# A change to a kernel

A Trainium2 kernel in Tile for eight cores. Each change is traced through the code before it is run; then its result is given, and at the end why.

## The inputs

From the reference program:

~~~python
D_MODEL = 1024
BATCH = 1
SEQ = 256
DEPTH = 1
HEAD_DIM = D_MODEL // 16
N_FOX_HEADS = 8
N_MOBA_HEADS = 8
FOX_WIDTH = N_FOX_HEADS * HEAD_DIM
MOBA_WIDTH = N_MOBA_HEADS * HEAD_DIM
IN_COLS = 3 * FOX_WIDTH + N_FOX_HEADS + 3 * MOBA_WIDTH + 2 * D_MODEL
Q_BLOCK = 128
MOBA_BLOCK = 256
MOBA_TOPK = 3
MOBA_Q_CHUNK = 32
PEER_HEADS = 8
PEER_N_KEYS = 128
PEER_N_EXPERTS = PEER_N_KEYS * PEER_N_KEYS
PEER_TOPK = 16
PEER_QUERY_DIM = 256
PEER_HALF = PEER_QUERY_DIM // 2
PEER_TOKEN_CHUNK = 128
EPS = 1e-6
NEG = -1e30
kernel_name = "hybrid_fox_moba_peer_adaln_block"
_drawn_inputs = setup_float32
def setup_float32(seed: int = 0) -> dict:
    key = jax.random.key(0)
    ks = jax.random.split(key, 20)
    D = D_MODEL
    nrm = lambda k, shape, s: jax.random.normal(k, shape, jnp.float32) * s
    return {
        "x": nrm(ks[0], (BATCH, SEQ, D), 1.0),
        "c": nrm(ks[1], (BATCH, D), 1.0),
        "w_ada": nrm(ks[2], (DEPTH, D, 6 * D), D ** -0.5),
        "b_ada": nrm(ks[3], (DEPTH, 6 * D), 0.02),
        "norm1_g": 1.0 + nrm(ks[4], (DEPTH, D), 0.05),
        "w_in": nrm(ks[5], (DEPTH, D, IN_COLS), D ** -0.5),
        "b_fgate": jnp.linspace(1.0, 4.0, N_FOX_HEADS, dtype=jnp.float32)[None, :] + nrm(ks[6], (DEPTH, N_FOX_HEADS), 0.1),
        "fox_q_g": 1.0 + nrm(ks[7], (DEPTH, HEAD_DIM), 0.05),
        "fox_k_g": 1.0 + nrm(ks[8], (DEPTH, HEAD_DIM), 0.05),
        "moba_q_g": 1.0 + nrm(ks[9], (DEPTH, HEAD_DIM), 0.05),
        "moba_k_g": 1.0 + nrm(ks[10], (DEPTH, HEAD_DIM), 0.05),
        "w_up_fox": nrm(ks[11], (DEPTH, FOX_WIDTH, D), FOX_WIDTH ** -0.5),
        "w_up_moba": nrm(ks[12], (DEPTH, MOBA_WIDTH, D), MOBA_WIDTH ** -0.5),
        "w_out": nrm(ks[13], (DEPTH, D, D), D ** -0.5),
        "norm2_g": 1.0 + nrm(ks[14], (DEPTH, D), 0.05),
        "w_peer_q": nrm(ks[15], (DEPTH, D, PEER_HEADS * PEER_QUERY_DIM), D ** -0.5),
        "peer_sub_keys": nrm(ks[16], (DEPTH, PEER_HEADS, 2, PEER_N_KEYS, PEER_HALF), PEER_HALF ** -0.5),
        "peer_u": nrm(ks[17], (DEPTH, PEER_N_EXPERTS, D), D ** -0.5),
        "peer_v": nrm(ks[18], (DEPTH, PEER_N_EXPERTS, D), (PEER_HEADS * PEER_TOPK) ** -0.5),
    }
def setup_float32(seed=0):
    import zlib
    import numpy as np
    out = dict(_drawn_inputs(seed))
    spreads = {}
    factors = {'b_ada': 3.555,
     'norm1_g': 3.81,
     'fox_q_g': 8.0,
     'fox_k_g': 8.0,
     'moba_q_g': 8.0,
     'moba_k_g': 8.0,
     'norm2_g': 7.963}
    for name, (base, spread) in spreads.items():
        noise = np.random.default_rng([zlib.crc32(name.encode()), seed]).standard_normal(out[name].shape)
        drawn = base * np.exp(spread * noise) if base else spread * noise
        out[name] = jnp.asarray(drawn.astype(out[name].dtype))
    for name, factor in factors.items():
        out[name] = (out[name] * factor).astype(out[name].dtype)
    return out
def setup_inputs():
    return {k: jnp.asarray(v).astype(jnp.bfloat16) for k, v in setup_float32(0).items()}
~~~

## The kernel

This version passes the check below.

~~~python
import concourse.bass as bass
from concourse import mybir
F32 = mybir.dt.float32
BF = mybir.dt.bfloat16
U32 = mybir.dt.uint32
AL = mybir.AluOpType
ACT = mybir.ActivationFunctionType
AX = mybir.AxisListType
GROUPS = [list(range(8))]
ALL = ("core_a", "core_b", "hbm")
def input_shard_spec():
    return {
        "c": (None, ALL),
        "w_ada": (None, ALL, None),
        "w_up_fox": (None, None, ALL),
        "w_up_moba": (None, None, ALL),
        "w_out": (None, ALL, None),
        "w_peer_q": (None, None, ALL),
        "peer_sub_keys": (None, ALL, None, None, None),
        "peer_u": (None, ALL, None),
        "peer_v": (None, ALL, None),
    }
def kernel(tc, ins, outs):
    nc = tc.nc
    V, S, P, T = nc.vector, nc.scalar, nc.gpsimd, nc.tensor
    mm = T.matmul
    def exchange(dst, src, pat, kind):
        with tc.collective(replica_groups=GROUPS, shared_outs=[dst], sems=1) as cc:
            (r,) = cc.sems
            inc = cc.remote_dma_broadcast_einops(dst, src, remote_sem=r, **{kind: pat})
            cc.wait_inc(r, inc, acquire=[dst])
    def gather(dst, src):
        exchange(dst, src, "R p f -> S p R f", "repeat")
    def alltoall(dst, src):
        exchange(dst, src, "R p S f -> S p R f", "rearrange")
    def dep(later, earlier, sync=True):
        cls = mybir.DependencyClass.Sync if sync else mybir.DependencyClass.NoSync
        tc.add_manual_dep(later.ins, earlier.ins.name, mybir.DependencyInfo(cls, mybir.DependencyReason.DATA),
                          reason="order")
    with tc.sbuf_pool(name="sb", bufs=1) as sb, tc.psum_pool(name="ps", bufs=6) as psp, \
            tc.psum_pool(name="pr", bufs=2) as psr:
        shared = {"xn": "s0", "ga": "s0", "wa2": "s2", "wt": "s2", "wa1": "s3", "gs0": "s3", "xT": "s4", "gs1": "s4",
                  "sq": "s5", "h2": "s5", "hh": "s6", "oa0": "s6", "hl": "s7", "oa1": "s7", "wg": "s8", "ob0": "s8",
                  "wi": "s9", "ob1": "s9", "ya": "s10", "yo_s": "s10", "xo_s": "s11", "yo_r": "s11"}
        def tile(name, shape, dt=F32):
            return sb.tile(shape, dt, name=name, tag=shared.get(name, name))
        def bank(name, dt=F32, pool=psp):
            n = 512 if dt == F32 else 1024
            return pool.tile([128, n], dt, name=name, tag="bank")
        last_act = [S.preload_act_table_set("natural_log_exp_and_others")]
        def act(*a, **k):
            i = S.activation(*a, **k)
            dep(i, last_act[0], sync=False)
            return i
        def switch(name, prev):
            i = S.preload_act_table_set(name)
            dep(i, prev, sync=False)
            last_act[0] = i
            return i
        win = ins["w_in"][0]
        cc_ = tile("cc", [128, 1], BF)
        S.dma_start(out=cc_[:], in_=ins["c"][0].rearrange("(p o) -> p o", o=1))
        xT = tile("xT", [128, 8, 256], BF)
        nc.sync.dma_start_transpose(out=xT[:], in_=ins["x"][0])
        wa1 = tile("wa1", [128, 2048], BF)
        nc.sync.dma_start(out=wa1[:], in_=ins["w_ada"][0, :, 0:2048])
        pid = nc.sync.partition_id()
        pidv = V.partition_id()
        vec = tile("vec", [72, 128], BF)
        V.memset(vec[64:72, :], 0.0)
        S.dma_start(out=vec[0:8, :], in_=ins["norm1_g"][0].rearrange("(k p) -> k p", p=128))
        S.dma_start(out=vec[8:16, :], in_=ins["norm2_g"][0].rearrange("(k p) -> k p", p=128))
        S.dma_start(out=vec[16:64, :], in_=ins["b_ada"][0].rearrange("(k p) -> k p", p=128))
        for row, lo, nm in ((64, 0, "fox_q_g"), (64, 64, "moba_q_g"), (65, 0, "fox_k_g"), (65, 64, "moba_k_g")):
            S.dma_start(out=vec[row:row + 1, lo:lo + 64], in_=ins[nm][:, :])
        brow = tile("brow", [128, 8], BF)
        V.memset(brow[:], 0.0)
        S.dma_start(out=brow[0:1, :], in_=ins["b_fgate"][:, :])
        wi = tile("wi", [128, 8, 392], BF)
        def load_wi(j, o):
            return nc.sync.dma_start(out=wi[:, :, j * 64:(j + 1) * 64],
                                     in_=win[:, bass.ds(pid * 64 + o, 64)].rearrange("(k p) c -> p k c", p=128))
        for j, o in enumerate((0, 1544, 512)):
            load_wi(j, o)
        ones_b = tile("ones_b", [128, 128], BF)
        V.memset(ones_b[:], 1.0)
        ident = tile("ident", [128, 128], BF)
        P.affine_select(out=ident[:], in_=ones_b[:], pattern=[[1, 128]], base=0, channel_multiplier=-1,
                        compare_op=AL.is_equal, fill=0.0)
        eps = tile("eps", [128, 1])
        V.memset(eps[:], 1e-6)
        bones = tile("bones", [128, 128])
        V.memset(bones[:], 0.0)
        V.memset(bones[0:64, 0:64], 1.0)
        V.memset(bones[64:128, 64:128], 1.0)
        ones_f = tile("ones_f", [128, 128])
        P.memset(ones_f[:], 1.0)
        identf = tile("identf", [128, 128])
        P.affine_select(out=identf[:], in_=ones_f[:], pattern=[[1, 128]], base=0, channel_multiplier=-1,
                        compare_op=AL.is_equal, fill=0.0)
        tri = tile("tri", [128, 256])
        P.memset(tri[:, 128:256], 1.0)
        P.affine_select(out=tri[:, 0:128], in_=ones_f[:], pattern=[[1, 128]], base=0, channel_multiplier=-1,
                        compare_op=AL.is_ge, fill=0.0)
        negm = tile("negm", [128, 128], BF)
        zer = tile("zer", [128, 128])
        P.memset(zer[:], 0.0)
        P.affine_select(out=negm[:], in_=zer[:], pattern=[[-1, 128]], base=0, channel_multiplier=1,
                        compare_op=AL.is_ge, fill=-1e30)
        slopes = tile("slopes", [128, 8])
        for r in range(8):
            P.memset(slopes[:, r:r + 1], 8.0 * 2.0 ** -(r + 1))
        alib = tile("alib", [128, 256], BF)
        kpos = tile("kpos", [1, 256])
        P.iota(kpos[:], pattern=[[1, 256]], base=0, channel_multiplier=0, allow_small_or_imprecise_dtypes=True)
        P.memset(alib[:], 0.0)
        iota = tile("iota", [128, 128, 16], BF)
        iok = tile("iok", [128, 16, 16], BF)
        P.iota(iota[:], pattern=[[1, 128], [0, 16]], base=0, channel_multiplier=0, allow_small_or_imprecise_dtypes=True)
        P.iota(iok[:], pattern=[[0, 16], [1, 16]], base=0, channel_multiplier=0, allow_small_or_imprecise_dtypes=True)
        ec = tile("ec", [128, 1])
        act(ec[:], cc_[:], ACT.Exp, scale=-1.0)
        V.tensor_scalar_add(ec[:], ec[:], 1.0)
        V.reciprocal(ec[:], ec[:])
        V.tensor_tensor(ec[:], ec[:], cc_[:], AL.mult)
        sc = tile("sc", [128, 2], BF)
        V.tensor_copy(sc[:, 0:1], ec[:])
        V.tensor_tensor(sc[:, 1:2], ec[:], sc[:, 0:1], AL.subtract)
        def modulation(name, w, n):
            pm = bank(f"pm{name}")
            for j in range(n):
                i_ = mm(pm[:, 2 * j:2 * j + 2], w[:, j * 128:(j + 1) * 128], sc[:], start=(j == 0), stop=(j == n - 1))
            mp = tile(f"mp{name}", [128, n])
            V.tensor_reduce(mp[:], pm[:, 0:2 * n].rearrange("p (j two) -> p j two", two=2), AX.X, AL.add)
            mg = tile(f"mg{name}", [128, 8, n])
            gather(mg[:], mp[:])
            m = tile(f"m{name}", [128, n])
            V.tensor_reduce(m[:], mg[:].rearrange("p r j -> p j r"), AX.X, AL.add)
            return m, i_
        m1, mod_mm = modulation("1", wa1, 16)
        for j, o in ((3, 2056), (4, 1024), (5, 2568)):
            i_ = load_wi(j, o)
            if j == 3:
                dep(i_, mod_mm)
        nc.sync.dma_start(out=wi[:, :, 384:392], in_=win[:, 1536:1544].rearrange("(k p) c -> p k c", p=128))
        sq = tile("sq", [128, 2, 8, 128], BF)
        xv = xT[:].rearrange("p k (b t) -> p b k t", b=2)
        V.tensor_tensor(sq[:, 0], xv[:, 0], xv[:, 0], AL.mult)
        act(sq[:, 1], xv[:, 1], ACT.Square)
        rst = tile("rst", [128, 2, 128])
        xn = tile("xn", [128, 2, 8, 128])
        for b in range(2):
            ps = bank(f"ssq{b}")
            for k in range(8):
                mm(ps[:, 0:128], ones_b[:], sq[:, b, k, :], start=(k == 0), stop=(k == 7))
            act(rst[:, b], ps[:, 0:128], ACT.Ln, scale=1.0 / 1024, bias=eps[:])
            act(rst[:, b], rst[:, b], ACT.Exp, scale=-0.5)
        V.tensor_tensor(xn[:, 0], xv[:, 0], rst[:, 0].unsqueeze(1).to_broadcast([128, 8, 128]), AL.mult)
        P.tensor_tensor(xn[:, 1], xv[:, 1], rst[:, 1].unsqueeze(1).to_broadcast([128, 8, 128]), AL.mult)
        pvt = bank("pvt", BF)
        T.transpose(pvt[:, 0:72], vec[:], ident[0:72, 0:72])
        vt = tile("vt", [128, 72])
        V.tensor_copy(vt[:], pvt[:, 0:72])
        gg = tile("gg", [128, 1])
        V.tensor_tensor(gg[:], vt[:, 64:65], vt[:, 65:66], AL.mult)
        bvt = vt[:, 16:64]
        a1 = tile("a1", [128, 8])
        V.tensor_tensor(a1[:], m1[:, 8:16], bvt[:, 8:16], AL.add)
        V.scalar_tensor_tensor(a1[:], a1[:], 1.0, vt[:, 0:8], AL.add, AL.mult)
        sh1 = tile("sh1", [128, 8])
        bhl = tile("bhl", [128, 8, 2], BF)
        V.tensor_tensor(sh1[:], m1[:, 0:8], bvt[:, 0:8], AL.add)
        V.tensor_copy(bhl[:, :, 0], sh1[:])
        V.tensor_tensor(bhl[:, :, 1], sh1[:], bhl[:, :, 0], AL.subtract)
        hh = tile("hh", [128, 2, 8, 128], BF)
        hl = tile("hl", [128, 2, 8, 128], BF)
        for b in range(2):
            for k in range(8):
                act(hh[:, b, k, :], xn[:, b, k, :], ACT.Copy, scale=a1[:, k:k + 1])
                V.scalar_tensor_tensor(hl[:, b, k, :], xn[:, b, k, :], a1[:, k:k + 1], hh[:, b, k, :], AL.mult, AL.subtract)
        uT = tile("uT", [128, 8, 2048], BF)
        def load_u(i):
            return nc.sync.dma_start_transpose(out=uT[:, :, i * 256:(i + 1) * 256],
                                               in_=ins["peer_u"][0, i * 256:(i + 1) * 256, :])
        for i in range(3):
            load_u(i)
        kT = tile("kT", [128, 256], BF)
        nc.sync.dma_start_transpose(out=kT[:].unsqueeze(1), in_=ins["peer_sub_keys"][0, 0].rearrange("a n c -> (a n) c"))
        wg = tile("wg", [128, 8, 2, 128], BF)
        for j in range(2):
            nc.sync.dma_start(out=wg[:, :, j, :],
                              in_=win[:, bass.ds(pid * 128 + 3080 + j * 1024, 128)].rearrange("(k p) c -> p k c", p=128))
        wup = tile("wup", [128, 8, 128], BF)
        nc.sync.dma_start(out=wup[0:64], in_=ins["w_up_fox"][0].rearrange("(h p) c -> p h c", p=64))
        nc.sync.dma_start(out=wup[64:128], in_=ins["w_up_moba"][0].rearrange("(h p) c -> p h c", p=64))
        wo = tile("wo", [128, 1024], BF)
        wq = tile("wq", [128, 8, 256], BF)
        wa2 = tile("wa2", [128, 4096], BF)
        vv = tile("vv", [128, 16, 1024], BF)
        def load_v(i, src="peer_v"):
            return nc.sync.dma_start(out=vv[:, 2 * i:2 * i + 2, :],
                                     in_=ins[src][0, i * 256:(i + 1) * 256, :].rearrange("(a p) d -> p a d", p=128))
        bcol = tile("bcol", [128, 3])
        fbias = tile("fbias", [128, 8])
        pbias = bank("pbias")
        for j in range(2):
            for k in range(8):
                mm(pbias[:, 2 * j:2 * j + 2], wi[:, k, j * 128:(j + 1) * 128], bhl[:, k, :],
                   start=(j == 0 and k == 0), stop=(j == 1 and k == 7))
        V.tensor_reduce(bcol[:, 0:2], pbias[:, 0:4].rearrange("p (j two) -> p j two", two=2), AX.X, AL.add)
        def value_bias():
            pvb = bank("pvb")
            for k in range(8):
                mm(pvb[:, 0:2], wi[:, k, 256:384], bhl[:, k, :], start=(k == 0), stop=False)
            for c in range(2):
                for k in range(8):
                    mm(pvb[:, 16:24], bhl[:, k, c:c + 1].to_broadcast([128, 128]), wi[:, k, 384:392], start=False, stop=False)
            mm(pvb[:, 16:24], ones_b[:], brow[:], start=False, stop=True)
            V.tensor_reduce(bcol[:, 2:3], pvb[:, 0:2], AX.X, AL.add)
            V.tensor_copy(fbias[:], pvb[:, 16:24])
        qkn = tile("qkn", [128, 2, 256])
        qkb = tile("qkb", [128, 2, 256])
        sqk = tile("sqk", [128, 2, 256])
        rqk = tile("rqk", [128, 2, 256])
        vs = tile("vs", [128, 2, 128], BF)
        fz = tile("fz", [128, 2])
        fa = tile("fa", [128, 2])
        lf = tile("lf", [128, 2])
        def project(b):
            pz = bank(f"pz{b}")
            for k in range(8):
                for j in range(2):
                    mm(pz[:, j * 128:(j + 1) * 128], wi[:, k, j * 128:(j + 1) * 128], hh[:, b, k, :],
                       start=(k == 0 and j == 0), stop=False)
            for k in range(8):
                for j in range(2):
                    mm(pz[:, j * 128:(j + 1) * 128], wi[:, k, j * 128:(j + 1) * 128], hl[:, b, k, :],
                       start=False, stop=(k == 7 and j == 1))
            for j in range(2):
                act(sqk[:, b, j * 128:(j + 1) * 128], pz[:, j * 128:(j + 1) * 128], ACT.Square, bias=bcol[:, j:j + 1])
            V.tensor_scalar(qkb[:, b, 0:128], pz[:, 0:128], bcol[:, 0:1], gg[:, 0:1], AL.add, AL.mult)
            V.tensor_scalar(qkb[:, b, 128:256], pz[:, 128:256], bcol[:, 1:2], None, AL.add)
            pn = bank(f"pn{b}")
            mm(pn[:, 0:256], bones[:], sqk[:, b], start=True, stop=True)
            act(rqk[:, b], pn[:, 0:256], ACT.Ln, scale=1.0 / 64, bias=eps[:])
            act(rqk[:, b], rqk[:, b], ACT.Exp, scale=-0.5)
            if b == 0:
                value_bias()
            pv = bank(f"pv{b}")
            for k in range(8):
                mm(pv[:, 0:136], hh[:, b, k, :], wi[:, k, 256:392], start=(k == 0), stop=False)
            for k in range(8):
                mm(pv[:, 128:136], hl[:, b, k, :], wi[:, k, 384:392], start=False, stop=(k == 7))
            o = slice(b, b + 1)
            V.tensor_tensor(fz[:, o], pv[:, bass.ds(pidv + 128, 1)], fbias[:, bass.ds(pidv, 1)], AL.add)
            V.scalar_tensor_tensor(fa[:, o], fz[:, o], -1.0, fz[:, o], AL.mult, AL.min)
            act(fa[:, o], fa[:, o], ACT.Exp)
            act(fa[:, o], fa[:, o], ACT.Ln, bias=1.0)
            V.tensor_scalar(fz[:, o], fz[:, o], 0.0, None, AL.min)
            V.tensor_tensor(lf[:, o], fa[:, o], fz[:, o], AL.subtract)
            V.tensor_scalar(lf[:, o], lf[:, o], 8.0, None, AL.mult)
            V.tensor_tensor(qkn[:, b], qkb[:, b], rqk[:, b], AL.mult)
            V.tensor_copy(vs[:, b], pv[:, 0:128])
        pb = tile("pb", [128, 2, 384], BF)
        pe = tile("pe", [128, 2, 384])
        pt = tile("pt", [128, 2, 384], BF)
        y_own = tile("y_own", [128, 2, 128], BF)
        ya = tile("ya", [128, 2, 8, 128], BF)
        rz = tile("rz", [128, 2, 2])
        def scores(q):
            c0, n = ((0, 128), (128, 256))[q]
            pss = [bank(f"s{q}{h}")[:, 0:n] for h in range(2)]
            mm(pss[1], ones_b[:], alib[:, 0:n], start=True, stop=False)
            mm(pss[0], lf[:, 0:1].to_broadcast([128, 128]), tri[:, 0:n], start=True, stop=False)
            if q:
                mm(pss[0][:, 128:256], lf[:, 1:2].to_broadcast([128, 128]), tri[:, 0:128], start=False, stop=False)
            mx = tile(f"mx{q}", [128, 2])
            for h in range(2):
                mm(pss[h][:, n - 128:n], ident[:], negm[:], start=False, stop=False)
            for h in range(2):
                r_ = slice(64 * h, 64 * h + 64)
                for kb in range(q + 1):
                    mm(pss[h][:, kb * 128:(kb + 1) * 128], qkn[r_, q, 0:128], qkn[r_, kb, 128:256],
                       start=False, stop=(kb == q))
                V.tensor_reduce(mx[:, h:h + 1], pss[h], AX.X, AL.max)
            nm = tile(f"nm{q}", [128, 2])
            V.tensor_scalar(nm[:], mx[:], -0.125, None, AL.mult)
            zs = tile(f"zs{q}", [128, 2])
            for h in range(2):
                act(pe[:, h, c0:c0 + n], pss[h], ACT.Exp, scale=0.125, bias=nm[:, h:h + 1],
                    accum_out=zs[:, h:h + 1])
            V.reciprocal(rz[:, q], zs[:])
            for h in range(2):
                V.tensor_scalar(pb[:, h, c0:c0 + n], pe[:, h, c0:c0 + n], rz[:, q, h:h + 1], None, AL.mult)
        def values(q):
            c0, n = ((0, 128), (128, 256))[q]
            ptp = bank(f"ptp{q}", BF)
            ptv = ptp[:, 0:2 * n].rearrange("p (h c) -> p h c", h=2)
            for h in range(2):
                for c in range(0, n, 128):
                    T.transpose(ptv[:, h, c:c + 128], pb[:, h, c0 + c:c0 + c + 128], ident[:])
            V.tensor_copy(pt[:, 0, c0:c0 + n], ptv[:, 0, :])
            S.copy(pt[:, 1, c0:c0 + n], ptv[:, 1, :])
            py = bank(f"py{q}")
            for h in range(2):
                r_ = slice(64 * h, 64 * h + 64)
                for kb in range(q + 1):
                    mm(py[r_, 0:128], vs[:, kb, r_], pt[:, h, c0 + kb * 128:c0 + (kb + 1) * 128],
                       start=(kb == 0), stop=(kb == q))
            i_ = V.tensor_scalar(y_own[:, q], py[:, 0:128], bcol[:, 2:3], None, AL.add)
            gather(ya[:, q], y_own[:, q])
            return i_
        def transpose_u(e):
            pu_ = bank(f"ut{e}", BF)
            for k in range(8):
                T.transpose(pu_[:, k * 128:(k + 1) * 128], vv[:, e, k * 128:(k + 1) * 128], ident[:])
            S.copy(uT[:, :, e * 128:(e + 1) * 128], pu_[:].rearrange("p (k c) -> p k c", k=8))
        sg = tile("sg", [128, 2, 256])
        gb = tile("gb", [128, 2])
        def gate_bias():
            pgb = bank("pgb")
            for j in range(2):
                for k in range(8):
                    mm(pgb[:, 2 * j:2 * j + 2], wg[:, k, j, :], bhl[:, k, :], start=(j == 0 and k == 0), stop=(j == 1 and k == 7))
            V.tensor_reduce(gb[:], pgb[:, 0:4].rearrange("p (j two) -> p j two", two=2), AX.X, AL.add)
        def gates(b):
            pg = bank(f"pg{b}")
            for j in range(2):
                for k in range(8):
                    mm(pg[:, j * 128:(j + 1) * 128], wg[:, k, j, :], hh[:, b, k, :], start=(j == 0 and k == 0),
                       stop=(j == 1 and k == 7))
            for j in range(2):
                V.tensor_scalar(sg[:, b, j * 128:(j + 1) * 128], pg[:, j * 128:(j + 1) * 128], gb[:, j:j + 1], -40.0,
                                AL.add, AL.max)
            act(sg[:, b], sg[:, b], ACT.Exp, scale=-1.0)
            act(sg[:, b], sg[:, b], ACT.Ln, bias=1.0)
            act(sg[:, b], sg[:, b], ACT.Exp, scale=-1.0)
        mxa = tile("mxa", [128, 2, 256])
        mix = tile("mix", [128, 2, 128], BF)
        xo_s = tile("xo_s", [128, 2, 8, 8, 16], BF)
        xo_r = tile("xo_r", [128, 2, 8, 128], BF)
        x2 = tile("x2", [128, 2, 8, 16])
        x2d = tile("x2d", [128, 2, 8, 16])
        sq2 = tile("sq2", [128, 2, 8, 16], BF)
        rs2 = tile("rs2", [128, 2, 16])
        xa2 = tile("xa2", [128, 2, 8, 16])
        h2o = tile("h2o", [128, 2, 8, 16], BF)
        h2 = tile("h2", [128, 2, 8, 128], BF)
        h2v = h2[:].rearrange("p b r (k t) -> p b k r t", k=8)
        def bc(ap):
            return ap.unsqueeze(2).to_broadcast([128, 8, 16])
        def sum_over_cores(name, rec):
            pr_ = bank(name)
            for r in range(8):
                i_ = mm(pr_[:, 0:128], ident[:], rec[:, r, :], start=(r == 0), stop=(r == 7))
            return pr_[:, 0:128], i_
        first_up = []
        def mixer(b):
            for j in range(2):
                pu = bank(f"pu{b}{j}")
                for h in range(8):
                    i_ = mm(pu[:, 0:128], wup[64 * j:64 * j + 64, h, :], ya[64 * j:64 * j + 64, b, h, :],
                            start=(h == 0), stop=(h == 7))
                first_up.append(i_)
                V.tensor_tensor(mxa[:, b, j * 128:(j + 1) * 128], sg[:, b, j * 128:(j + 1) * 128], pu[:, 0:128], AL.mult)
            V.tensor_tensor(mix[:, b], mxa[:, b, 0:128], mxa[:, b, 128:256], AL.add)
            for g in range(2):
                po = bank(f"xo{b}{g}")
                for i in range(4):
                    d = 4 * g + i
                    mm(po[:, i * 128:(i + 1) * 128], wo[:, d * 128:(d + 1) * 128], mix[:, b], start=True, stop=True)
                (V.tensor_copy if g else S.copy)(xo_s[:, b, :, 4 * g:4 * g + 4, :].rearrange("p s i t -> p i s t"),
                                                 po[:].rearrange("p (i s t) -> p i s t", i=4, s=8))
            alltoall(xo_r[:, b], xo_s[:, b].rearrange("p s i t -> p s (i t)"))
        def second_norm(b):
            red, first = sum_over_cores(f"xor{b}", xo_r[:, b])
            V.tensor_tensor(x2[:, b], red.rearrange("p (k t) -> p k t", k=8), bc(gate1), AL.mult)
            V.tensor_tensor(x2[:, b], x2[:, b], xo[:, b], AL.add)
            act(sq2[:, b], x2[:, b], ACT.Square)
            ps2 = bank(f"ssq2{b}")
            for k in range(8):
                mm(ps2[:, 0:16], ones_b[:], sq2[:, b, k, :], start=(k == 0), stop=(k == 7))
            act(rs2[:, b], ps2[:, 0:16], ACT.Ln, scale=1.0 / 1024, bias=eps[:])
            last_ln = act(rs2[:, b], rs2[:, b], ACT.Exp, scale=-0.5)
            V.tensor_tensor(xa2[:, b], x2[:, b], bc(a2[:]), AL.mult)
            V.tensor_tensor(xa2[:, b], xa2[:, b], rs2[:, b].unsqueeze(1).to_broadcast([128, 8, 16]), AL.mult)
            V.tensor_tensor(h2o[:, b], xa2[:, b], bc(shift2), AL.add)
            gather(h2[:, b], h2o[:, b].rearrange("p k t -> p (k t)"))
            return last_ln, first
        V.tensor_scalar(alib[0:1, :], kpos[:], slopes[0:1, bass.ds(pidv, 1)], None, AL.mult)
        xo = tile("xo", [128, 2, 8, 16])
        for b in range(2):
            V.tensor_copy(xo[:, b], xT[:, :, bass.ds(pidv * 16 + b * 128, 16)])
        project(0)
        project(1)
        scores(0)
        y_sent = values(0)
        dep(nc.sync.dma_start(out=wo[:], in_=ins["w_out"][0]), y_sent)
        nc.sync.dma_start(out=wa2[:], in_=ins["w_ada"][0, :, 2048:6144])
        scores(1)
        gate_bias()
        gates(0)
        y_sent = values(1)
        mixer(0)
        m2, _ = modulation("2", wa2, 32)
        V.tensor_tensor(m2[:], m2[:], bvt[:, 16:48], AL.add)
        gate1, shift2, scale2, gate2 = (m2[:, 8 * i:8 * i + 8] for i in range(4))
        a2 = tile("a2", [128, 8])
        V.scalar_tensor_tensor(a2[:], scale2, 1.0, vt[:, 8:16], AL.add, AL.mult)
        g2c = tile("g2c", [128, 1])
        V.tensor_copy(g2c[:], m2[:, bass.ds(pidv + 24, 1)])
        gates(1)
        dep(load_v(3, "peer_u"), first_up[0])
        nc.sync.dma_start(out=wq[:], in_=ins["w_peer_q"][0].rearrange("(k p) c -> p k c", p=128))
        mixer(1)
        dep(load_v(4, "peer_u"), first_up[2])
        transpose_u(6)
        transpose_u(7)
        _, first = second_norm(0)
        dep(load_v(5, "peer_u"), first)
        last_ln, first = second_norm(1)
        dep(load_v(6, "peer_u"), first)
        load_v(7, "peer_u")
        switch("gelu_apprx_tanh_and_others", last_ln)
        for b in range(2):
            alltoall(x2d[:, b], x2[:, b])
        for e in range(8, 12):
            transpose_u(e)
        qT = tile("qT", [128, 2, 256], BF)
        st = tile("st", [128, 2, 2, 16])
        it = tile("it", [128, 2, 2, 16], U32)
        itb = tile("itb", [128, 2, 2, 16], BF)
        tv = tile("tv", [128, 2, 16])
        tp = tile("tp", [128, 2, 16], U32)
        pkk = tile("pkk", [128, 2, 3, 16])
        cand = tile("cand", [128, 2, 16, 16])
        gz = tile("gz", [128, 2])
        nv = tile("nv", [128, 2])
        gx = tile("gx", [128, 2, 16])
        gd = tile("gd", [128, 2, 16])
        pab = tile("pab", [128, 2, 2, 16], U32)
        pabf = tile("pabf", [128, 2, 2, 16], BF)
        oh = tile("oh", [128, 2, 2, 16, 16], BF)
        pkT = tile("pkT", [16, 2, 3, 128], BF)
        pr = tile("pr", [128, 2, 3, 16], BF)
        def queries(b):
            p_ = bank(f"pqq{b}")
            for half in range(2):
                for k in range(8):
                    mm(p_[:, half * 128:(half + 1) * 128], wq[:, k, half * 128:(half + 1) * 128], h2v[:, b, k],
                       start=(k == 0), stop=(k == 7))
            S.copy(qT[:, :, b * 128:(b + 1) * 128], p_[:, 0:256].rearrange("p (h t) -> p h t", h=2))
            psc = bank(f"psc{b}", pool=psr)
            for half in range(2):
                mm(psc[:, half * 128:(half + 1) * 128], qT[:, half, b * 128:(b + 1) * 128],
                   kT[:, half * 128:(half + 1) * 128], start=True, stop=True)
            return psc
        def route_halves(b, psc):
            for half in range(2):
                o = psc[:, half * 128:(half + 1) * 128]
                w = tile(f"w{b}{half}", [128, 128])
                V.max(st[:, b, half, 0:8], o)
                V.match_replace(w[:], st[:, b, half, 0:8], o, -3e38)
                V.max(st[:, b, half, 8:16], w[:])
                V.max_index(it[:, b, half, 0:8], st[:, b, half, 0:8], o)
                V.max_index(it[:, b, half, 8:16], st[:, b, half, 8:16], w[:])
        def route(b):
            V.tensor_tensor(cand[:, b], st[:, b, 0, :].unsqueeze(2).to_broadcast([128, 16, 16]),
                            st[:, b, 1, :].unsqueeze(1).to_broadcast([128, 16, 16]), AL.add)
            V.tensor_copy(itb[:, b], it[:, b])
            cv_ = cand[:, b].rearrange("p a c -> p (a c)")
            w = tile(f"wc{b}", [128, 256])
            V.max(tv[:, b, 0:8], cv_)
            V.match_replace(w[:], tv[:, b, 0:8], cv_, -3e38)
            V.max(tv[:, b, 8:16], w[:])
            V.tensor_scalar(nv[:, b:b + 1], tv[:, b, 0:1], -0.5, None, AL.mult)
            act(gx[:, b], tv[:, b], ACT.Tanh, scale=0.5, bias=nv[:, b:b + 1])
            V.max_index(tp[:, b, 0:8], tv[:, b, 0:8], cv_)
            V.max_index(tp[:, b, 8:16], tv[:, b, 8:16], w[:])
            V.tensor_scalar(gd[:, b], gx[:, b], -1.0, 1.0, AL.mult, AL.add)
            V.reciprocal(gd[:, b], gd[:, b])
            V.scalar_tensor_tensor(gx[:, b], gx[:, b], 1.0, gd[:, b], AL.add, AL.mult)
            V.tensor_reduce(gz[:, b:b + 1], gx[:, b], AX.X, AL.add)
            V.reciprocal(gz[:, b:b + 1], gz[:, b:b + 1])
            V.tensor_scalar(pkk[:, b, 2, :], gx[:, b], gz[:, b:b + 1], None, AL.mult)
            V.tensor_scalar(pab[:, b, 0], tp[:, b], 4, None, AL.logical_shift_right)
            V.tensor_scalar(pab[:, b, 1], tp[:, b], 15, None, AL.bitwise_and)
            V.tensor_copy(pabf[:, b], pab[:, b])
            V.tensor_tensor(oh[:, b].rearrange("p h k a -> p (h k) a"),
                            pabf[:, b].rearrange("p h k -> p (h k)").unsqueeze(2).to_broadcast([128, 32, 16]),
                            iok[:, 0:1, :].to_broadcast([128, 32, 16]), AL.is_equal)
            V.tensor_tensor(oh[:, b], oh[:, b], itb[:, b].unsqueeze(2).to_broadcast([128, 2, 16, 16]), AL.mult)
            V.tensor_reduce(pkk[:, b, 0:2, :], oh[:, b], AX.X, AL.add)
        def send_routes(b):
            ppk = bank(f"ppk{b}", pool=psr)
            for v_ in range(3):
                T.transpose(ppk[0:16, v_ * 128:(v_ + 1) * 128], pkk[:, b, v_, :], identf[:])
            S.copy(pkT[:, b].rearrange("p v t -> p (v t)"), ppk[0:16, 0:384])
            exchange(pr[:, b], pkT[:, b], "R k v (S t) -> S (R k) v t", "rearrange")
        gr = tile("gr", [128, 2, 8, 16, 16], BF)
        hots = {}
        def one_hots(b):
            oa = tile(f"oa{b}", [128, 128, 16], BF)
            ob = tile(f"ob{b}", [128, 128, 16], BF)
            for dst, v_ in ((ob, 1), (oa, 0)):
                V.tensor_tensor(dst[:], pr[:, b, v_, :].unsqueeze(1).to_broadcast([128, 128, 16]), iota[:], AL.is_equal)
            V.tensor_tensor(ob[:], ob[:], pr[:, b, 2, :].unsqueeze(1).to_broadcast([128, 128, 16]), AL.mult)
            hots[b] = oa, ob
        def densify(b):
            oa, ob = hots[b]
            gs = tile(f"gs{b}", [128, 128, 16], BF)
            for g in range(4):
                pgm = bank(f"pgm{b}{g}")
                pgv = pgm[:].rearrange("p (i t) -> p i t", t=4)
                for t in range(4):
                    mm(pgv[:, :, t], ob[:, :, 4 * g + t], oa[:, :, 4 * g + t], start=True, stop=True)
                (V.tensor_copy if g % 2 else S.copy)(gs[:, :, 4 * g:4 * g + 4], pgv)
            alltoall(gr[:, b].rearrange("p r i t -> p r (i t)"), gs[:].rearrange("p (s i) t -> p s (i t)", s=8))
        ga = tile("ga", [128, 2, 16, 128], BF)
        wt = tile("wt", [128, 2, 16, 128], BF)
        yo_s = tile("yo_s", [128, 2, 8, 128], BF)
        yo_r = tile("yo_r", [128, 2, 8, 128], BF)
        def experts_a(b, g):
            pa = bank(f"pa{b}{g}")
            for i in range(4):
                e = 4 * g + i
                for k in range(8):
                    mm(pa[:, i * 128:(i + 1) * 128], uT[:, k, e * 128:(e + 1) * 128], h2v[:, b, k],
                       start=(k == 0), stop=(k == 7))
            act(ga[:, b, 4 * g:4 * g + 4].rearrange("p e t -> p (e t)"), pa[:], ACT.Gelu_apprx_tanh)
        def weigh(b):
            for e in range(0, 16, 4):
                V.tensor_tensor(wt[:, b, e:e + 4, :].rearrange("p e (r t) -> p e r t", r=8),
                                ga[:, b, e:e + 4].rearrange("p e (r t) -> p e r t", r=8),
                                gr[:, b, :, e:e + 4, :].rearrange("p r e t -> p e r t"), AL.mult)
        def experts_y(b, g):
            py_ = bank(f"yo{b}{g}")
            for e in range(16):
                for i in range(4):
                    d = 4 * g + i
                    mm(py_[:, i * 128:(i + 1) * 128], vv[:, e, d * 128:(d + 1) * 128], wt[:, b, e, :],
                       start=(e == 0 and i == 0), stop=(e == 15 and i == 3))
            for i in range(2):
                (V.tensor_copy if i else S.copy)(
                    yo_s[:, b, 4 * g + 2 * i:4 * g + 2 * i + 2, :].rearrange("p i t -> p (i t)"),
                    py_[:, 256 * i:256 * i + 256])
        def send_y(b):
            alltoall(yo_r[:, b], yo_s[:, b])
        def finish(b):
            red, _ = sum_over_cores(f"yor{b}", yo_r[:, b])
            o = tile(f"o{b}", [128, 128], BF)
            V.scalar_tensor_tensor(o[:], red, g2c[:, 0:1], x2d[:, b].rearrange("p r t -> p (r t)"), AL.mult, AL.add)
            pt_ = bank(f"pot{b}", BF)
            T.transpose(pt_[:, 0:128], o[:], ident[:])
            orow = tile(f"orow{b}", [128, 128], BF)
            V.tensor_copy(orow[:], pt_[:, 0:128])
            oall = tile(f"oall{b}", [128, 8, 128], BF)
            gather(oall[:], orow[:])
            nc.sync.dma_start(out=outs[0][0, b * 128:(b + 1) * 128, :], in_=oall[:].rearrange("p r d -> p (r d)"))
        psc0 = queries(0)
        experts_a(0, 0)
        psc1 = queries(1)
        route_halves(0, psc0)
        route(0)
        send_routes(0)
        experts_a(0, 1)
        experts_a(1, 0)
        for e in range(12, 16):
            transpose_u(e)
        for i in range(8):
            load_v(i)
        experts_a(0, 2)
        route_halves(1, psc1)
        one_hots(0)
        experts_a(0, 3)
        densify(0)
        route(1)
        send_routes(1)
        experts_a(1, 1)
        weigh(0)
        one_hots(1)
        experts_y(0, 0)
        densify(1)
        experts_y(0, 1)
        send_y(0)
        for g in range(2, 4):
            experts_a(1, g)
        weigh(1)
        experts_y(1, 0)
        finish(0)
        experts_y(1, 1)
        send_y(1)
        finish(1)
~~~

## The check

Each version is built for the chip and then run in the instruction-level simulator with its race detector on. The run must end, and the outputs must be finite and agree with the reference within bounds. A version can fail by a data race, a semaphore race, a deadlock, NaN or inf, wrong values, a read of memory that it has not written, or a refusal by the build. The simulator fills memory that was never written with NaN and refuses most reads of bytes that still belong to an earlier tile. Tile gives a tile its slot at its first write; tiles of one tag take their slots in the order in which the code first writes them, while other ready work may be reordered; a deadlock over slots is found when the kernel is built.

## Change 1, to the kernel above

~~~diff
--- before.py
+++ after.py
@@ -39,8 +39,8 @@
                           reason="order")
     with tc.sbuf_pool(name="sb", bufs=1) as sb, tc.psum_pool(name="ps", bufs=6) as psp, \
             tc.psum_pool(name="pr", bufs=2) as psr:
-        shared = {"xn": "s0", "ga": "s0", "wa2": "s2", "wt": "s2", "wa1": "s3", "gs0": "s3", "xT": "s4", "gs1": "s4",
-                  "sq": "s5", "h2": "s5", "hh": "s6", "oa0": "s6", "hl": "s7", "oa1": "s7", "wg": "s8", "ob0": "s8",
+        shared = {"wa2": "s2", "wt": "s2", "wa1": "s3", "gs0": "s3", "xr": "s4", "gs1": "s4",
+                  "junk": "s5", "h2": "s5", "hh": "s6", "oa0": "s6", "hl": "s7", "oa1": "s7", "wg": "s8", "ob0": "s8",
                   "wi": "s9", "ob1": "s9", "ya": "s10", "yo_s": "s10", "xo_s": "s11", "yo_r": "s11"}
         def tile(name, shape, dt=F32):
             return sb.tile(shape, dt, name=name, tag=shared.get(name, name))
@@ -58,30 +58,37 @@
             last_act[0] = i
             return i
         win = ins["w_in"][0]
+        last_load = []
+        def load(out, in_, after=None):
+            i = nc.sync.dma_start(out=out, in_=in_)
+            if last_load:
+                dep(i, last_load[-1], sync=False)
+            last_load.append(i)
+            if after is not None:
+                dep(i, after)
+            return i
         cc_ = tile("cc", [128, 1], BF)
         S.dma_start(out=cc_[:], in_=ins["c"][0].rearrange("(p o) -> p o", o=1))
-        xT = tile("xT", [128, 8, 256], BF)
-        nc.sync.dma_start_transpose(out=xT[:], in_=ins["x"][0])
-        wa1 = tile("wa1", [128, 2048], BF)
-        nc.sync.dma_start(out=wa1[:], in_=ins["w_ada"][0, :, 0:2048])
-        pid = nc.sync.partition_id()
-        pidv = V.partition_id()
         vec = tile("vec", [72, 128], BF)
         V.memset(vec[64:72, :], 0.0)
         S.dma_start(out=vec[0:8, :], in_=ins["norm1_g"][0].rearrange("(k p) -> k p", p=128))
         S.dma_start(out=vec[8:16, :], in_=ins["norm2_g"][0].rearrange("(k p) -> k p", p=128))
         S.dma_start(out=vec[16:64, :], in_=ins["b_ada"][0].rearrange("(k p) -> k p", p=128))
-        for row, lo, nm in ((64, 0, "fox_q_g"), (64, 64, "moba_q_g"), (65, 0, "fox_k_g"), (65, 64, "moba_k_g")):
-            S.dma_start(out=vec[row:row + 1, lo:lo + 64], in_=ins[nm][:, :])
+        xr = tile("xr", [128, 2, 1024], BF)
+        load(xr[:, 0], ins["x"][0, 0:128])
+        wa1 = tile("wa1", [128, 2048], BF)
+        load(wa1[:], ins["w_ada"][0, :, 0:2048])
+        load(xr[:, 1], ins["x"][0, 128:256])
+        pid = nc.sync.partition_id()
+        pidv = V.partition_id()
+        wi = tile("wi", [128, 8, 392], BF)
+        def load_wi(j, o, after=None):
+            return load(wi[:, :, j * 64:(j + 1) * 64],
+                        win[:, bass.ds(pid * 64 + o, 64)].rearrange("(k p) c -> p k c", p=128), after)
+        for j, o in enumerate((0, 1544)):
+            load_wi(j, o)
         brow = tile("brow", [128, 8], BF)
         V.memset(brow[:], 0.0)
-        S.dma_start(out=brow[0:1, :], in_=ins["b_fgate"][:, :])
-        wi = tile("wi", [128, 8, 392], BF)
-        def load_wi(j, o):
-            return nc.sync.dma_start(out=wi[:, :, j * 64:(j + 1) * 64],
-                                     in_=win[:, bass.ds(pid * 64 + o, 64)].rearrange("(k p) c -> p k c", p=128))
-        for j, o in enumerate((0, 1544, 512)):
-            load_wi(j, o)
         ones_b = tile("ones_b", [128, 128], BF)
         V.memset(ones_b[:], 1.0)
         ident = tile("ident", [128, 128], BF)
@@ -138,32 +145,44 @@
             V.tensor_reduce(m[:], mg[:].rearrange("p r j -> p j r"), AX.X, AL.add)
             return m, i_
         m1, mod_mm = modulation("1", wa1, 16)
+        load_wi(2, 512, after=mod_mm)
         for j, o in ((3, 2056), (4, 1024), (5, 2568)):
-            i_ = load_wi(j, o)
-            if j == 3:
-                dep(i_, mod_mm)
-        nc.sync.dma_start(out=wi[:, :, 384:392], in_=win[:, 1536:1544].rearrange("(k p) c -> p k c", p=128))
-        sq = tile("sq", [128, 2, 8, 128], BF)
-        xv = xT[:].rearrange("p k (b t) -> p b k t", b=2)
-        V.tensor_tensor(sq[:, 0], xv[:, 0], xv[:, 0], AL.mult)
-        act(sq[:, 1], xv[:, 1], ACT.Square)
-        rst = tile("rst", [128, 2, 128])
-        xn = tile("xn", [128, 2, 8, 128])
+            load_wi(j, o)
+        load(wi[:, :, 384:392], win[:, 1536:1544].rearrange("(k p) c -> p k c", p=128))
+        for row, lo, nm in ((64, 0, "fox_q_g"), (64, 64, "moba_q_g"), (65, 0, "fox_k_g"), (65, 64, "moba_k_g")):
+            load(vec[row:row + 1, lo:lo + 64], ins[nm][:, :])
+        load(brow[0:1, :], ins["b_fgate"][:, :])
+        junk = tile("junk", [128, 1024], BF)
+        rst = tile("rst", [128, 2])
+        xn = []
         for b in range(2):
-            ps = bank(f"ssq{b}")
-            for k in range(8):
-                mm(ps[:, 0:128], ones_b[:], sq[:, b, k, :], start=(k == 0), stop=(k == 7))
-            act(rst[:, b], ps[:, 0:128], ACT.Ln, scale=1.0 / 1024, bias=eps[:])
-            act(rst[:, b], rst[:, b], ACT.Exp, scale=-0.5)
-        V.tensor_tensor(xn[:, 0], xv[:, 0], rst[:, 0].unsqueeze(1).to_broadcast([128, 8, 128]), AL.mult)
-        P.tensor_tensor(xn[:, 1], xv[:, 1], rst[:, 1].unsqueeze(1).to_broadcast([128, 8, 128]), AL.mult)
+            o = slice(b, b + 1)
+            act(junk[:], xr[:, b], ACT.Square, accum_out=rst[:, o])
+            act(rst[:, o], rst[:, o], ACT.Ln, scale=1.0 / 1024, bias=eps[:])
+            act(rst[:, o], rst[:, o], ACT.Exp, scale=-0.5)
+            dgh = tile(f"dgh{b}", [128, 128], BF)
+            dgl = tile(f"dgl{b}", [128, 128], BF)
+            V.tensor_scalar(dgh[:], ident[:], rst[:, o], None, AL.mult)
+            V.scalar_tensor_tensor(dgl[:], ident[:], rst[:, o], dgh[:], AL.mult, AL.subtract)
+            for g in range(2):
+                px = bank(f"px{b}{g}")
+                for i in range(4):
+                    k = 4 * g + i
+                    for n_, dg in ((0, dgh), (1, dgl)):
+                        mm(px[:, i * 128:(i + 1) * 128], xr[:, b, k * 128:(k + 1) * 128], dg[:], start=(n_ == 0), stop=(n_ == 1))
+                    xn.append(px[:, i * 128:(i + 1) * 128])
         pvt = bank("pvt", BF)
-        T.transpose(pvt[:, 0:72], vec[:], ident[0:72, 0:72])
-        vt = tile("vt", [128, 72])
-        V.tensor_copy(vt[:], pvt[:, 0:72])
+        T.transpose(pvt[:, 0:64], vec[0:64, :], ident[0:64, 0:64])
+        vt = tile("vt", [128, 64])
+        V.tensor_copy(vt[:], pvt[:, 0:64])
+        bvt = vt[:, 16:64]
         gg = tile("gg", [128, 1])
-        V.tensor_tensor(gg[:], vt[:, 64:65], vt[:, 65:66], AL.mult)
-        bvt = vt[:, 16:64]
+        def gains():
+            pgt = bank("pgt", BF)
+            T.transpose(pgt[:, 0:2], vec[64:66, :], ident[64:66, 64:66])
+            V.tensor_copy(gt[:], pgt[:, 0:2])
+            V.tensor_tensor(gg[:], gt[:, 0:1], gt[:, 1:2], AL.mult)
+        gt = tile("gt", [128, 2])
         a1 = tile("a1", [128, 8])
         V.tensor_tensor(a1[:], m1[:, 8:16], bvt[:, 8:16], AL.add)
         V.scalar_tensor_tensor(a1[:], a1[:], 1.0, vt[:, 0:8], AL.add, AL.mult)
@@ -176,30 +195,28 @@
         hl = tile("hl", [128, 2, 8, 128], BF)
         for b in range(2):
             for k in range(8):
-                act(hh[:, b, k, :], xn[:, b, k, :], ACT.Copy, scale=a1[:, k:k + 1])
-                V.scalar_tensor_tensor(hl[:, b, k, :], xn[:, b, k, :], a1[:, k:k + 1], hh[:, b, k, :], AL.mult, AL.subtract)
+                act(hh[:, b, k, :], xn[8 * b + k], ACT.Copy, scale=a1[:, k:k + 1])
+                V.scalar_tensor_tensor(hl[:, b, k, :], xn[8 * b + k], a1[:, k:k + 1], hh[:, b, k, :], AL.mult, AL.subtract)
         uT = tile("uT", [128, 8, 2048], BF)
-        def load_u(i):
-            return nc.sync.dma_start_transpose(out=uT[:, :, i * 256:(i + 1) * 256],
-                                               in_=ins["peer_u"][0, i * 256:(i + 1) * 256, :])
-        for i in range(3):
-            load_u(i)
-        kT = tile("kT", [128, 256], BF)
-        nc.sync.dma_start_transpose(out=kT[:].unsqueeze(1), in_=ins["peer_sub_keys"][0, 0].rearrange("a n c -> (a n) c"))
+        xw = tile("xw", [32, 1024], BF)
+        for b in range(2):
+            load(xw[b * 16:(b + 1) * 16, :], ins["x"][0, bass.ds(pid * 16 + b * 128, 16)])
+        wup = tile("wup", [128, 8, 128], BF)
+        load(wup[0:64], ins["w_up_fox"][0].rearrange("(h p) c -> p h c", p=64))
+        load(wup[64:128], ins["w_up_moba"][0].rearrange("(h p) c -> p h c", p=64))
         wg = tile("wg", [128, 8, 2, 128], BF)
         for j in range(2):
-            nc.sync.dma_start(out=wg[:, :, j, :],
-                              in_=win[:, bass.ds(pid * 128 + 3080 + j * 1024, 128)].rearrange("(k p) c -> p k c", p=128))
-        wup = tile("wup", [128, 8, 128], BF)
-        nc.sync.dma_start(out=wup[0:64], in_=ins["w_up_fox"][0].rearrange("(h p) c -> p h c", p=64))
-        nc.sync.dma_start(out=wup[64:128], in_=ins["w_up_moba"][0].rearrange("(h p) c -> p h c", p=64))
+            load(wg[:, :, j, :], win[:, bass.ds(pid * 128 + 3080 + j * 1024, 128)].rearrange("(k p) c -> p k c", p=128))
         wo = tile("wo", [128, 1024], BF)
+        load(wo[:], ins["w_out"][0])
+        wa2 = tile("wa2", [128, 4096], BF)
+        load(wa2[:], ins["w_ada"][0, :, 2048:6144])
+        kr = tile("kr", [128, 2, 128], BF)
         wq = tile("wq", [128, 8, 256], BF)
-        wa2 = tile("wa2", [128, 4096], BF)
         vv = tile("vv", [128, 16, 1024], BF)
-        def load_v(i, src="peer_v"):
-            return nc.sync.dma_start(out=vv[:, 2 * i:2 * i + 2, :],
-                                     in_=ins[src][0, i * 256:(i + 1) * 256, :].rearrange("(a p) d -> p a d", p=128))
+        def load_v(i, after=None, src="peer_v"):
+            return load(vv[:, 2 * i:2 * i + 2, :],
+                        ins[src][0, i * 256:(i + 1) * 256, :].rearrange("(a p) d -> p a d", p=128), after)
         bcol = tile("bcol", [128, 3])
         fbias = tile("fbias", [128, 8])
         pbias = bank("pbias")
@@ -314,7 +331,7 @@
             pu_ = bank(f"ut{e}", BF)
             for k in range(8):
                 T.transpose(pu_[:, k * 128:(k + 1) * 128], vv[:, e, k * 128:(k + 1) * 128], ident[:])
-            S.copy(uT[:, :, e * 128:(e + 1) * 128], pu_[:].rearrange("p (k c) -> p k c", k=8))
+            (V.tensor_copy if e in (1, 3, 5) else S.copy)(uT[:, :, e * 128:(e + 1) * 128], pu_[:].rearrange("p (k c) -> p k c", k=8))
         sg = tile("sg", [128, 2, 256])
         gb = tile("gb", [128, 2])
         def gate_bias():
@@ -369,9 +386,10 @@
                 for i in range(4):
                     d = 4 * g + i
                     mm(po[:, i * 128:(i + 1) * 128], wo[:, d * 128:(d + 1) * 128], mix[:, b], start=True, stop=True)
-                (V.tensor_copy if g else S.copy)(xo_s[:, b, :, 4 * g:4 * g + 4, :].rearrange("p s i t -> p i s t"),
+                i_ = (V.tensor_copy if g else S.copy)(xo_s[:, b, :, 4 * g:4 * g + 4, :].rearrange("p s i t -> p i s t"),
                                                  po[:].rearrange("p (i s t) -> p i s t", i=4, s=8))
             alltoall(xo_r[:, b], xo_s[:, b].rearrange("p s i t -> p s (i t)"))
+            return i_
         def second_norm(b):
             red, first = sum_over_cores(f"xor{b}", xo_r[:, b])
             V.tensor_tensor(x2[:, b], red.rearrange("p (k t) -> p k t", k=8), bc(gate1), AL.mult)
@@ -384,24 +402,37 @@
             last_ln = act(rs2[:, b], rs2[:, b], ACT.Exp, scale=-0.5)
             V.tensor_tensor(xa2[:, b], x2[:, b], bc(a2[:]), AL.mult)
             V.tensor_tensor(xa2[:, b], xa2[:, b], rs2[:, b].unsqueeze(1).to_broadcast([128, 8, 16]), AL.mult)
-            V.tensor_tensor(h2o[:, b], xa2[:, b], bc(shift2), AL.add)
+            done = V.tensor_tensor(h2o[:, b], xa2[:, b], bc(shift2), AL.add)
             gather(h2[:, b], h2o[:, b].rearrange("p k t -> p (k t)"))
-            return last_ln, first
+            return last_ln, first, done
+        xo = tile("xo", [128, 2, 8, 16])
+        kT = tile("kT", [128, 256], BF)
+        def own_tokens():
+            pw = bank("pw", BF)
+            for k in range(8):
+                T.transpose(pw[:, k * 32:(k + 1) * 32], xw[:, k * 128:(k + 1) * 128], ident[0:32, 0:32])
+            V.tensor_copy(xo[:].rearrange("p b k t -> p k b t"), pw[:, 0:256].rearrange("p (k b t) -> p k b t", k=8, b=2))
+        def keys():
+            pk_ = bank("pkt", BF)
+            for a in range(2):
+                T.transpose(pk_[:, a * 128:(a + 1) * 128], kr[:, a, :], ident[:])
+            S.copy(kT[:], pk_[:, 0:256])
+        project(0)
         V.tensor_scalar(alib[0:1, :], kpos[:], slopes[0:1, bass.ds(pidv, 1)], None, AL.mult)
-        xo = tile("xo", [128, 2, 8, 16])
-        for b in range(2):
-            V.tensor_copy(xo[:, b], xT[:, :, bass.ds(pidv * 16 + b * 128, 16)])
-        project(0)
+        gains()
         project(1)
         scores(0)
         y_sent = values(0)
-        dep(nc.sync.dma_start(out=wo[:], in_=ins["w_out"][0]), y_sent)
-        nc.sync.dma_start(out=wa2[:], in_=ins["w_ada"][0, :, 2048:6144])
+        load_v(0, y_sent, "peer_u")
         scores(1)
         gate_bias()
         gates(0)
         y_sent = values(1)
-        mixer(0)
+        load_v(1, y_sent, "peer_u")
+        own_tokens()
+        load_v(2, mixer(0), "peer_u")
+        transpose_u(0)
+        transpose_u(1)
         m2, _ = modulation("2", wa2, 32)
         V.tensor_tensor(m2[:], m2[:], bvt[:, 16:48], AL.add)
         gate1, shift2, scale2, gate2 = (m2[:, 8 * i:8 * i + 8] for i in range(4))
@@ -410,22 +441,21 @@
         g2c = tile("g2c", [128, 1])
         V.tensor_copy(g2c[:], m2[:, bass.ds(pidv + 24, 1)])
         gates(1)
-        dep(load_v(3, "peer_u"), first_up[0])
-        nc.sync.dma_start(out=wq[:], in_=ins["w_peer_q"][0].rearrange("(k p) c -> p k c", p=128))
-        mixer(1)
-        dep(load_v(4, "peer_u"), first_up[2])
-        transpose_u(6)
-        transpose_u(7)
-        _, first = second_norm(0)
-        dep(load_v(5, "peer_u"), first)
-        last_ln, first = second_norm(1)
-        dep(load_v(6, "peer_u"), first)
-        load_v(7, "peer_u")
+        load(wq[:], ins["w_peer_q"][0].rearrange("(k p) c -> p k c", p=128))
+        load(kr[:], ins["peer_sub_keys"][0, 0].rearrange("a n c -> n a c"))
+        load_v(3, mixer(1), "peer_u")
+        transpose_u(2)
+        transpose_u(3)
+        _, first, h2_done = second_norm(0)
+        load_v(4, h2_done, "peer_u")
+        transpose_u(4)
+        transpose_u(5)
+        last_ln, first, h2_done = second_norm(1)
+        load_v(5, h2_done, "peer_u")
         switch("gelu_apprx_tanh_and_others", last_ln)
-        for b in range(2):
-            alltoall(x2d[:, b], x2[:, b])
-        for e in range(8, 12):
+        for e in range(6, 8):
             transpose_u(e)
+        keys()
         qT = tile("qT", [128, 2, 256], BF)
         st = tile("st", [128, 2, 2, 16])
         it = tile("it", [128, 2, 2, 16], U32)
@@ -527,7 +557,7 @@
                 for k in range(8):
                     mm(pa[:, i * 128:(i + 1) * 128], uT[:, k, e * 128:(e + 1) * 128], h2v[:, b, k],
                        start=(k == 0), stop=(k == 7))
-            act(ga[:, b, 4 * g:4 * g + 4].rearrange("p e t -> p (e t)"), pa[:], ACT.Gelu_apprx_tanh)
+            return act(ga[:, b, 4 * g:4 * g + 4].rearrange("p e t -> p (e t)"), pa[:], ACT.Gelu_apprx_tanh)
         def weigh(b):
             for e in range(0, 16, 4):
                 V.tensor_tensor(wt[:, b, e:e + 4, :].rearrange("p e (r t) -> p e r t", r=8),
@@ -558,25 +588,39 @@
             gather(oall[:], orow[:])
             nc.sync.dma_start(out=outs[0][0, b * 128:(b + 1) * 128, :], in_=oall[:].rearrange("p r d -> p (r d)"))
         psc0 = queries(0)
-        experts_a(0, 0)
+        done = experts_a(0, 0)
+        load_v(6, done, "peer_u")
         psc1 = queries(1)
         route_halves(0, psc0)
         route(0)
+        for e in range(8, 10):
+            transpose_u(e)
+        done = experts_a(0, 1)
+        load_v(7, done, "peer_u")
         send_routes(0)
-        experts_a(0, 1)
-        experts_a(1, 0)
+        for b in range(2):
+            alltoall(x2d[:, b], x2[:, b])
+        for e in range(10, 12):
+            transpose_u(e)
+        done = experts_a(0, 2)
+        load_v(0, done)
+        load_v(1)
         for e in range(12, 16):
             transpose_u(e)
-        for i in range(8):
-            load_v(i)
-        experts_a(0, 2)
         route_halves(1, psc1)
         one_hots(0)
-        experts_a(0, 3)
+        done = experts_a(0, 3)
+        load_v(2, done)
+        load_v(3)
         densify(0)
         route(1)
         send_routes(1)
-        experts_a(1, 1)
+        done = experts_a(1, 0)
+        load_v(4, done)
+        load_v(5)
+        done = experts_a(1, 1)
+        load_v(6, done)
+        load_v(7)
         weigh(0)
         one_hots(1)
         experts_y(0, 0)
~~~

### Trace

1. Hunks in diff order.
 - Tag map: `xn`/`ga` leave s0; `xr` replaces `xT` in s4 (with `gs1`); `junk` replaces `sq` in s5 (with `h2`).
 - New helper `load`: chains sync-queue loads by NoSync edges, with an optional Sync edge `after`.
 - Input loads: plain `xr[128,2,1024]` instead of the transposing `xT`; the gain rows of `vec` and `brow` move to sync.
 - First norm: `junk`, `rst[128,2]`, `dgh`/`dgl`, four `px` banks; `xn` becomes a list of PSUM slices.
 - `pvt` shrinks to 64 columns; `gg` moves into `gains()` with `gt` and bank `pgt`.
 - `hh`/`hl` read the `px` slices.
 - Transposing loads of `uT` and `kT` go; `xw`, `kr`, `own_tokens()`, `keys()` arrive; `wo` and `wa2` load earlier.
 - `transpose_u` picks VectorE for e in (1, 3, 5); `mixer`, `second_norm` and `experts_a` return instructions.
 - The main sequence is reordered: `project(0)`, then `alib`, then `gains()`, then `project(1)`; `load_v` order and the place of `x2d` change.

2. Tags. s4 is 4096 B for `xr` (2·1024·2) and 4096 B for `gs1`. s5 is 2048 B for `junk` and 4096 B for `h2`. `ga` now owns 8192 B, which s0 held before. Growth is `xw` 2048, `kr` 512, and four diagonals of 256 each, less about 1 KiB from `rst`: near 2.5 KiB. The large tiles add up to roughly 190 KiB against about 208 usable, so space is not tight. A search for old names finds no `xT`, `xv`, `sq` or `load_u` in the text left after the diff.

3. Could the load chain form a cycle? `xr[:,0]`, `wa1`, `xr[:,1]` and two `wi` parts need nothing. `load_wi(2, 512, after=mod_mm)` needs `wa1` and `sc`, both fed by earlier loads. The rest of `wi`, gains, `brow`, `xw`, `wup`, `wg`, `wo`, `wa2` follow. `load_v(0, y_sent)` needs `values(0)`, which uses `wi`; `load_v(2, mixer(0))` needs `wo`, `wup`, `wg`, all earlier. `load_v(4, h2_done)` needs `m2` (`wa2`) and `xo` (`xw`). `load_v(6, done)` needs `experts_a(0,0)`, which reads e = 0..3 of `uT`, from loads 0 and 1. `load_v(7)` needs e = 4..7, loads 2 and 3. The first value load needs e = 8..11, loads 4 and 5; `load_v(2, done)` needs e = 12..15, loads 6 and 7. Every `after` looks backward, so no cycle.

4. Are all `uT` columns written before use? Transposes come as 0,1; 2,3; 4,5; 6,7; 8,9; 10,11; 12..15. `experts_a(0,0)` follows 0..7, `(0,1)` follows 8,9, `(0,2)` follows 10,11, `(0,3)` follows 12..15. The value load into `vv[:, 0:2]` overwrites bytes read by `transpose_u(0)` and `(1)`; Tile tracks that write-after-read. Closed.

5. PSUM slots, bufs = 6. First writers in order: `pm1`, `px00`, `px01`, `px10`, `px11`, `pvt`: six. `pbias` takes `pm1`'s slot, free after the reduce into `mp1`. For `pz0` there is `pvt`'s, free once `vt` is copied out of it; `vt` feeds `a1`, which the `hh` that `pz0`'s matmuls read needs, so that slot is free by then. Closed.

6. Does one group in `px` destroy another? Each 128-column group runs start then stop before the next starts. The Trainium skill's PSUM page says `first_mm` clears bits over the bank, not data; a finished group loses only bits. The sums stand. The product is `xr` (token by feature) transposed against a diagonal of `rst`, giving feature by token, with `dgh + dgl` carrying the rounding remainder. Values agree with the old `xn`.

7. Operand legality. `act(hh…, xn[8*b+k])` reads one PSUM slice. `V.scalar_tensor_tensor(hl…, xn[…], a1, hh…)` has one PSUM tensor and one SBUF tensor, within the PSUM page's one-PSUM-input limit. `Square` writes bf16 `junk` and sums to fp32 `rst`; `Ln` reads `rst` afterwards. `T.transpose(pgt[:, 0:2], vec[64:66, :], ident[64:66, 64:66])` starts both operands at partition 64, a legal row group, with an even output count.

8. `own_tokens`: `xw` rows are b·16+t; `pw` columns are k·32+b·16+t; the view `(k b t)` matches `xo`. It is called before `second_norm(0)`. `keys`: `kr[:, a, :]` is n by c, transposed to c by n at columns a·128, as `kT` needs; it is called before `queries(0)`. Closed.

9. Who writes `gg` before its first read? The tile is made by `gg = tile("gg", [128, 1])`, which writes nothing. The removed line `V.tensor_tensor(gg[:], vt[:, 64:65], vt[:, 65:66], AL.mult)` ran at top level before any projection. The new writer `V.tensor_tensor(gg[:], gt[:, 0:1], gt[:, 1:2], AL.mult)` sits inside `gains()`, and runs only on its call.

10. The only call: the new sequence is `project(0)`, `V.tensor_scalar(alib[0:1, :], …)`, `gains()`, `project(1)`. The body of `project` is untouched and holds `V.tensor_scalar(qkb[:, b, 0:128], pz[:, 0:128], bcol[:, 0:1], gg[:, 0:1], AL.add, AL.mult)`. With b = 0 this reads `gg` before any instruction writing `gg` has been emitted.

11. Can scheduling save it? Dependencies follow the access history in program order: a read traced first has no producer, and the later write becomes a write-after-read behind it. So the scheduler may not put the `gains()` write in front of the read; the edge points the other way. No tag shares `gg`: `shared.get("gg", "gg")` gives its own tag with one slot, and nothing else fills those bytes. The tile also gets its slot only at first write, which comes after this read.

12. What the read meets: memory never written, NaN in the simulator, or a tile with no slot yet. Left alone, the NaN would enter `qkb[:, 0, 0:128]`, then `qkn[:, 0]`, then the scores for q = 0. The read itself comes first. For b = 1 the gain is in place, so only the first block is hit.

13. Remaining places, briefly. `alib` is still written before `scores(0)`, where its reader is. `gt` is made before `gains()` runs. `fbias` and `bcol` keep their order in `project(0)`. `x2d` is sent before `finish(0)` reads it. None adds a fault.

14. Weighing: loads, banks, tags and rearranged transposes close. One fault is certain on every schedule: `project(0)` uses `gg` ahead of `gains()`. It should be met as a read of unwritten memory, with NaN only its consequence. Forecast: failure by that read.

Verdict before the run: it reads memory that it has not written, or goes out of bounds (chance of passing: 3 in 100).

### Result

The version read memory that it had not written, or went out of bounds.

~~~text
concourse.bass_interp.WorkerFailure: Worker process crashed during simulation: 1 (exit code 1), 2 (exit code 1), 3 (exit code 1), 4 (exit code 1), 5 (exit code 1), 6 (exit code 1), 7 (exit code 1), 8 (exit code 1)
Worker 1 raised RuntimeError: Attempt to read data for sbuf tensor gg_266 (id: 38) accessed memory that's uninitialized
(The other workers' errors are in this exception's `raised`, and on stderr.)
~~~

## Trying a fix

Steps 9 to 11 found this fault. The message's `gg_266` is the tile `gg`, read as uninitialized SBUF by the `qkb` line of `project(0)`. Its only writer runs later, in `gains()`. The repair calls `gains()` before `project(0)`; the gain loads can stay late.

~~~diff
--- before.py
+++ after.py
@@ -418,7 +418,7 @@
                 T.transpose(pk_[:, a * 128:(a + 1) * 128], kr[:, a, :], ident[:])
             S.copy(kT[:], pk_[:, 0:256])
+        gains()
         project(0)
         V.tensor_scalar(alib[0:1, :], kpos[:], slopes[0:1, bass.ds(pidv, 1)], None, AL.mult)
-        gains()
         project(1)
         scores(0)
~~~

The product now writes `gg` before either projection reads it. The order of first writes becomes `pbias`, `pgt`, `pz0`: the slots of `pm1` and `pvt` are free for `pbias` and `pgt`, and for `pz0` that of `px00` comes free, released by the `hh` and `hl` lines, which need neither `gg` nor `pgt`. The gain loads wait at most for `mod_mm`, so no cycle arises. SBUF is unchanged. A fault that the early stop hid, in the later loads or collectives, is the remaining risk. Chance of passing: 88 in 100.

The patched version passed the check.

The run confirms that calling `gains()` first ends the failure; it was not run on a chip. The patch cures the fault. In the code the `pgt` transpose, which waits for the late gain loads, now stands before the matmuls of `project(0)`. A call inside `project`, for b = 0 after those matmuls and before the `qkb` line, would also order the write first.

## Why change 1 failed

The deciding rule is that a read depends on writes traced earlier; a write traced later is ordered behind it. It comes from Tile's access tracking, and the run agrees with it, since the read met bytes that were not yet written.

In the starting kernel a top-level write of `gg`, placed before any projection, protected the same reading line.

A chip would be harmed too: the code gives the query columns of the first 128 tokens whatever bytes lay in `gg` instead of the gain (not run).

The trace in hindsight. Steps 9 and 10 decided the verdict and hold, and the ordering argument of step 11 shows why no schedule helps. Step 12 left open whether the read meets unwritten memory or a tile without a slot; the message reports an uninitialized sbuf tensor, which settles that the build went through and the read failed in simulation. Step 11's remark that the slot comes after this read rests on the rule given under the check, that a tile gets its slot at its first write; the verdict did not need it.

The recounts hold: growth is 2048 + 512 + 4·256 − 1016 + 8 − 32 = 2544 bytes (the 8 for `gt` and the 32 less for `vt` are small terms that step 2 leaves out), with six PSUM tiles before `pbias`.

The runs showed no second fault. The patched version leaves the loads and tags of steps 2 to 8 unchanged, moves the bank `pgt` earlier, to between `pbias` and `pz0`, and passes.

To carry over. When a top-level write is moved into a helper function, find the helper's first call and compare it with the first read of the tile, including reads inside functions whose text the diff does not touch.
